# A change to a kernel

A Trainium2 kernel in raw Bass. Each change is traced through the code before it is run; then its result is given, and at the end why.

## The inputs

From the reference program:

~~~python
D_MODEL = 1024
BATCH = 1
SEQ = 1024
DEPTH = 1
CHUNK = 64
HEAD_DIM = 64
EPS = 1e-6
NEG_INF = -1e30
GDN_HEADS = D_MODEL // (2 * HEAD_DIM)
GDN_WIDTH = GDN_HEADS * HEAD_DIM
GDN_CONV = 4
SWA_Q_HEADS = D_MODEL // (2 * HEAD_DIM)
SWA_KV_HEADS = SWA_Q_HEADS // 4
SWA_WIDTH = SWA_Q_HEADS * HEAD_DIM
SWA_KV_WIDTH = SWA_KV_HEADS * HEAD_DIM
SWA_WINDOW = 128
SWA_WIN_CHUNKS = -(-SWA_WINDOW // CHUNK)
REL_BUCKETS = 32
REL_MAX_DIST = 128
MIX_WIDTH = GDN_WIDTH + SWA_WIDTH
IN_SIZES = (GDN_WIDTH, GDN_WIDTH, GDN_WIDTH, GDN_WIDTH, GDN_HEADS, GDN_HEADS, SWA_WIDTH, SWA_KV_WIDTH, SWA_KV_WIDTH)
IN_WIDTH = 4 * GDN_WIDTH + 2 * GDN_HEADS + SWA_WIDTH + 2 * SWA_KV_WIDTH
PEER_HEADS = 8
PEER_NKEYS = 128
PEER_EXPERTS = PEER_NKEYS * PEER_NKEYS
PEER_TOPK = 16
PEER_KEY_HALF = 128
PEER_BLOCK = 128
PLE_DIM = 256
kernel_name = 'hybrid_gdn_swa_peer_block'
_drawn_inputs = setup_inputs
def setup_inputs(seed: int = 0) -> dict:
    key = jax.random.key(seed)
    ks = jax.random.split(key, 21)
    f32 = jnp.float32
    L = DEPTH
    def nrm(k, shape, scale):
        return jax.random.normal(k, shape, f32) * scale
    def gain(k, shape):
        return 1.0 + 0.05 * jax.random.normal(k, shape, f32)
    return {
        'x': nrm(ks[0], (BATCH, SEQ, D_MODEL), 1.0),
        'p': nrm(ks[1], (DEPTH, BATCH, SEQ, PLE_DIM), 1.0),
        'g_mix': gain(ks[2], (L, D_MODEL)),
        'w_in': nrm(ks[3], (L, D_MODEL, IN_WIDTH), D_MODEL ** -0.5),
        'gdn_conv_w': nrm(ks[4], (L, GDN_CONV, 3 * GDN_WIDTH), GDN_CONV ** -0.5),
        'gdn_a_log': jnp.log(jax.random.uniform(ks[5], (L, GDN_HEADS), f32, 1.0, 16.0)),
        'gdn_dt_bias': jnp.log(jnp.expm1(jax.random.uniform(ks[6], (L, GDN_HEADS), f32, 1e-3, 0.1))),
        'gdn_norm_g': gain(ks[7], (L, HEAD_DIM)),
        'swa_q_norm_g': gain(ks[8], (L, HEAD_DIM)),
        'swa_k_norm_g': gain(ks[9], (L, HEAD_DIM)),
        'swa_sinks': nrm(ks[10], (L, SWA_Q_HEADS), 0.5),
        'rel_bias': nrm(ks[11], (REL_BUCKETS, SWA_Q_HEADS), 0.1),
        'w_out': nrm(ks[12], (L, MIX_WIDTH, D_MODEL), MIX_WIDTH ** -0.5),
        'g_ffn': gain(ks[13], (L, D_MODEL)),
        'peer_w_query': nrm(ks[14], (L, D_MODEL, PEER_HEADS * 2 * PEER_KEY_HALF), D_MODEL ** -0.5),
        'peer_sub_keys': nrm(ks[15], (L, 2, PEER_HEADS, PEER_NKEYS, PEER_KEY_HALF), PEER_KEY_HALF ** -0.5),
        'peer_u': nrm(ks[16], (L, PEER_EXPERTS, D_MODEL), D_MODEL ** -0.5),
        'peer_v': nrm(ks[17], (L, PEER_EXPERTS, D_MODEL), 0.3),
        'g_ple': gain(ks[18], (L, D_MODEL)),
        'ple_w_gate': nrm(ks[19], (L, D_MODEL, D_MODEL), D_MODEL ** -0.5),
        'ple_w_proj': nrm(ks[20], (L, PLE_DIM, D_MODEL), PLE_DIM ** -0.5),
    }
def setup_inputs(seed=0):
    import zlib
    import numpy as np
    out = dict(_drawn_inputs(seed))
    spreads = {}
    factors = {'swa_q_norm_g': 5.724,
     'swa_k_norm_g': 5.395,
     'swa_sinks': 8.0,
     'rel_bias': 3.615,
     'g_ple': 6.711}
    for name, (base, spread) in spreads.items():
        noise = np.random.default_rng([zlib.crc32(name.encode()), seed]).standard_normal(out[name].shape)
        drawn = base * np.exp(spread * noise) if base else spread * noise
        out[name] = __import__('jax').numpy.asarray(drawn.astype(out[name].dtype))
    for name, factor in factors.items():
        out[name] = (out[name] * factor).astype(out[name].dtype)
    return out
~~~

## The kernel

This version passes the check below. Parts that the changes do not touch are left out, as marked.

~~~python
from contextlib import ExitStack
import numpy as np
import concourse.bass as bass
from concourse import mybir
ALU = mybir.AluOpType
ACT = mybir.ActivationFunctionType
AX = mybir.AxisListType
F32 = mybir.dt.float32
U32 = mybir.dt.uint32
P = 128
D = 1024
DC = D // P
SEQ = 1024
NT = SEQ // P
# ... lines 15 to 20 left out
TOKW = 2832 - QKV
# ... lines 22 to 28 left out
RELS = 320
PLE = 256
PH = 8
NKEYS = 128
TOPK = 16
NHH = 2 * PH
SLOTS = PH * TOPK
G = 8
NG = SLOTS // G
QCOL = 256
NQ = PH * 2 * 128 // QCOL
# ... lines 40 to 51 stand in the diff
    n = np.abs(rel)
    large = exact + (np.log(np.maximum(n, 1) / exact) / np.log(REL_MAX_DIST / exact) * (half - exact)).astype(np.int32)
    return (rel > 0).astype(np.int32) * half + np.where(n < exact, n, np.minimum(large, half - 1)).astype(np.int32)
def constants():
    c = np.zeros((P, C_ALL), np.float32)
    i = np.arange(P)
    row, col = i[:, None], i[None, :]
# ... lines 59 to 65 left out
    for l in range(LEVELS):
        at = C_LEVEL + l * P
        c[:, at:at + P] = (row >> (l + 1) == col >> (l + 1)) & ((col >> l) & 1 == 1) & ((row >> l) & 1 == 0)
    w = np.arange(WIN)[None, :]
    seen = np.where(row < CHUNK, w < 2 * CHUNK, w >= CHUNK)
# ... lines 71 to 76 stand in the diff
                 swa_sinks, rel_bias, w_out, g_ffn, peer_w_query, peer_sub_keys, peer_u, peer_v, g_ple, ple_w_gate,
# ... lines 78 to 80 left out
    sub_keys, table_u, table_v = peer_sub_keys[0], peer_u[0], peer_v[0]
# ... lines 82 to 86 left out
    with ExitStack() as ctx:
        def signal(name):
            return ctx.enter_context(nc.semaphore(name))
# ... lines 90 to 123 left out
        c_pT_ready = signal("c_pT_ready")
# ... lines 125 to 138 stand in the diff
        v_landed = [signal(f"v_landed{u}") for u in range(G)]
        weights_ready = signal("weights_ready")
        diag_ready = signal("diag_ready")
# ... lines 142 to 145 left out
        vector_front = signal("vector_front")
        qkv_loaded = signal("qkv_loaded")
# ... lines 148 to 197 left out
        scores_ready = signal("scores_ready")
# ... lines 199 to 219 left out
        xb_ready = signal("xb_ready")
        vector_step = signal("vector_step")
        wait_carrier = signal("wait_carrier")
        def sb(where, name, shape, dt=F32):
            return where.enter_context(nc.sbuf_tensor(name, shape, dt))
        bank = [ctx.enter_context(nc.psum_tensor(f"bank{i}", [P, 512], F32)) for i in range(6)]
        acc = ctx.enter_context(nc.psum_tensor("expert_sum", [P, D], F32))
        cst = sb(ctx, "constants", [P, C_ALL])
        ident = cst[:, C_ID:C_ID + P]
# ... lines 229 to 240 left out
        with ExitStack() as a_ctx:
# ... lines 242 to 249 left out
            a_cv = [sb(a_ctx, f"conv_sum{u}", [P, SEQ]) for u in range(2)]
# ... lines 251 to 275 stand in the diff
            vcur = sb(b_ctx, "values_here", [P, P])
        def part(kb, cols):
            return arena[:, int(kb * KB):int(kb * KB) + cols]
# ... lines 279 to 287 left out
        amT = part(37.25, 8 * P).rearrange("p (s n) -> p s n", n=P)
# ... lines 289 to 295 stand in the diff
        nwT, u_sb, v_new, o_inter = knT, part(27.25, GW), part(29.25, GW), part(0, GW)
# ... lines 297 to 302 left out
        h1 = part(11.25, D)
        n2T = part(15.25, D).rearrange("p (c n) -> p c n", n=P)
        h_junk = part(0, D)
        qr = [part(19.25 + u, QCOL) for u in range(2)]
# ... lines 307 to 313 stand in the diff
        ctop = part(7, SLOTS).rearrange("p (h k) -> p h k", k=TOPK)
        cidx = part(7.5, SLOTS).rearrange("p (h k) -> p h k", k=TOPK).bitcast(U32)
        chalf = part(8, SLOTS).rearrange("p (h k) -> p h k", k=TOPK).bitcast(U32)
        chalf_f = part(8.5, 2 * SLOTS).rearrange("p (f s) -> p f s", f=2)
        e_half = part(9.5, 2 * SLOTS).rearrange("p (f s) -> p f s", f=2)
# ... lines 319 to 360 left out
        def _(sp):
# ... lines 362 to 364 left out
            with nc.allow_non_contiguous_dma("vectors of parameters, a few KB, loaded once"):
                sp.dma_start(g_mix_c[:], g_mix[0].rearrange("(c p) -> p c", p=P)).then_inc(g_mix_loaded, 16)
                w_in_v = w_in.rearrange("(c p) n -> p c n", p=P)
                for n in range(3):
                    cols = slice(n * 512, min(n * 512 + 512, TOKW))
# ... lines 370 to 413 left out
            sp.dma_start(bias_t[:], bass.AP(tensor=rel_dram.tensor, offset=WIN - 1 - CHUNK,
                                            ap=[[RELS - 1, P], [P * RELS, NH], [1, WIN]])).then_inc(bias_loaded, 16)
# ... lines 416 to 419 left out
            def experts_store(t):
                sp.wait_ge(h2_ready, (t + 1) * 2)
                sp.dma_start(h2_dram[bass.ds(t * P, P), :], h2_sb[:]).then_inc(h2_stored, 16)
            def front_loads(t):
                at = bass.ds(t * P, P)
                sp.wait_ge(vector_front, t)
                sp.sem_inc(wait_carrier)
                sp.dma_start(qkv_in, conv_dram.rearrange("(c p) n -> p c n", p=P)[:, :, at]).then_inc(qkv_loaded, 16)
                sp.dma_start(tokp, tok_dram[at, :]).then_inc(tok_loaded, 16)
                for i in range(NQ):
# ... lines 430 to 434 left out
                    if i >= 2:
                        sp.wait_ge(query_mm, t * NQ + i - 1)
# ... lines 437 to 444 left out
            sp.wait_ge(vector_front, NT)
            sp.wait_ge(h2_stored, 16 * (NT - 2))
            sp.dma_start(g_ple_b, g_ple.broadcast_to([P, D])).then_inc(c_gain_loaded, 16)
# ... lines 448 to 458 left out
            for u in range(2):
# ... lines 460 to 504 stand in the diff
                return nc.scalar.activation(out_, in_, func, **kw)
# ... lines 506 to 510 left out
            def token_out(t, u, more=True):
                act.wait_ge(a_nT_ready, (t + u + 1) * 2)
                nc.scalar.copy(a_nT[:, :, bass.ds((t + u) * P, P)], a_nTt[u][:]).then_inc(a_nT_copied, 1)
                for n, width in enumerate((512, 512, TOKW - 1024)):
# ... lines 515 to 517 left out
                    nc.scalar.copy(a_tok[u][:, n * 512:n * 512 + width], bank[2 + n][:, 0:width]).then_inc(a_tok_ready, 1)
# ... lines 519 to 530 left out
            def channel_pair(ct):
                for u in range(2):
                    for half in range(2):
                        act.wait_ge(a_channels_mm, (ct + u) * 2 + half + 1)
                        nc.scalar.copy(a_in[u][:, CONV - 1 + half * 512:CONV - 1 + half * 512 + 512],
                                            bank[2 * u + half][:, :]).then_inc(a_in_ready, 1)
# ... lines 537 to 540 left out
            for b in range(4):
                act.wait_ge(keys_T, b + 1)
                half, h0 = b // 2, (b % 2) * 4
                nc.scalar.copy(keysT[:].rearrange("p (h f) n -> p f h n", f=2)[:, half, h0:h0 + 4, :],
                               bank[4 + b % 2][:, :].rearrange("p (h n) -> p h n", n=P)).then_inc(keysT_ready, 1)
            for h in range(NH):
                act.wait_ge(rel_mm, h + 1)
                nc.scalar.copy(rel_rows[:, h, :], bank[4 + h % 2][:, 0:RELS]).then_inc(rel_rows_ready, 1)
# ... lines 549 to 606 left out
            def piece8(t):
# ... lines 608 to 620 left out
                nc.scalar.copy(mixT[:, 0:4, :].rearrange("p s n -> p (s n)"), bank[0][:, :]).then_inc(mix_ready, 1)
# ... lines 622 to 632 left out
            def piece11(t):
                act.wait_ge(av_mm, t + 1)
                nc.scalar.copy(mixT[:, 4:8, :].rearrange("p s n -> p (s n)"), bank[5][:, :]).then_inc(mix_ready, 1)
# ... lines 636 to 639 left out
            def normed_T(t):
                for i in range(2):
                    act.wait_ge(n2_T, 2 * t + i + 1)
                    nc.scalar.copy(n2T[:, 4 * i:4 * i + 4, :].rearrange("p s n -> p (s n)"), bank[2 + i][:, :]).then_inc(n2T_ready, 1)
            def query_pair(t, pair):
                for u in range(2):
                    act.wait_ge(query_mm, NQ * t + 2 * pair + u + 1)
                    nc.scalar.copy(qr[u], bank[4 - u][:, 0:QCOL]).then_inc(qr_ready, 1)
                for u in range(2):
                    act.wait_ge(qr_T, NQ * t + 2 * pair + u + 1)
                    nc.scalar.copy(qrT[u].rearrange("p s n -> p (s n)"),
                                   bank[(5, 2)[u]][:, 0:QCOL]).then_inc(qrT_ready, 1)
                for u in range(2):
                    act.wait_ge(score_mm, NQ * t + 2 * pair + u + 1)
                    at = 2 * (2 * pair + u)
                    nc.scalar.copy(scores[:, at:at + 2, :].rearrange("p s n -> p (s n)"),
                                   bank[u][:, 0:QCOL]).then_inc(scores_ready, 1)
            def piece_gate(t, cols=slice(0, SLOTS)):
                act.wait_ge(gate_arg, 1 if cols.stop == EARLY * G else t + 2)
                f(gate_new[:, cols], gate_new[:, cols], ACT.Exp).then_inc(gate_exp, 1)
            pieces = [lambda t: (piece0(t), piece1(t)), decays_of, lambda t: (piece2(t), piece3(t)),
                      lambda t: (level(t, 1), level(t, 2)), lambda t: (level(t, 3), level(t, 4)), piece6,
                      lambda t: (attention_norm(t), piece8(t)), lambda t: (piece9(t), piece10(t)),
# ... lines 663 to 690 stand in the diff
                else:
# ... lines 692 to 701 left out
            def gate_half(k, n):
                act.wait_ge(h1_mm, 2 * NT + 2 * k + n + 1)
                act.wait_ge(c_gated, k)
# ... lines 705 to 711 stand in the diff
                elif g == NG - 1:
                    pass
# ... lines 714 to 716 left out
                else:
# ... lines 718 to 724 stand in the diff
                gate_half(NT - 1, n)
        @block.tensor
        def _(pe):
            def mm(out_, lhsT, rhs, start=True, stop=True, **kw):
                return nc.tensor.matmul(out_, lhsT, rhs, start=start, stop=stop, **kw)
# ... lines 730 to 739 left out
            def project_tile(t, u):
                first = isinstance(t, int) and t + u == 0
# ... lines 742 to 784 left out
            for h in range(NH):
                if h >= 2:
                    pe.wait_ge(rel_rows_ready, h - 1)
                mm(bank[4 + h % 2][:, 0:RELS], rel_sb[:, h:h + 1].broadcast_to([REL_BUCKETS, P]),
                   cst[0:REL_BUCKETS, C_REL:C_REL + RELS]).then_inc(rel_mm, 1)
# ... lines 790 to 793 left out
            pe.wait_ge(a_in_ready, QKV // P * 2)
            def piece0(t):
                pe.wait_ge(vector_front, t)
                pe.wait_ge(qkv_loaded, (t + 1) * 16)
                for c in range(QKV // P):
                    last = turn(bank[c // 4][:, (c % 4) * P:(c % 4) * P + P], qkv_in[:, c, :])
                    if c % 4 == 3:
                        last.then_inc(qkv_tok, 1)
# ... lines 802 to 944 left out
            def piece12(t):
                fill(2)
                pe.wait_ge(xb_ready, t + 1)
# ... lines 948 to 953 left out
            def query_pair(t, pair):
                n = NQ * t + 2 * pair
                for u in range(2):
                    fill(1)
                    pe.wait_ge(wq_loaded[u], 8 * (QKV // P) + 16 * (NQ // 2) * t + 16 * pair + 16)
                    for c in range(DC):
                        last = mm(bank[4 - u][:, 0:QCOL], n2T[:, c, :], wq[u][:, c, :], c == 0, c == DC - 1)
                    last.then_inc(query_mm, 1)
                for u in range(2):
                    fill(1)
                    pe.wait_ge(qr_ready, n + u + 1)
                    for s in range(2):
                        last = turn(bank[(5, 2)[u]][:, s * P:s * P + P], qr[u][:, s * P:s * P + P])
                    last.then_inc(qr_T, 1)
                for u in range(2):
                    fill(1)
                    pe.wait_ge(qrT_ready, n + u + 1)
                    pe.wait_ge(scores_ready, n - 1 + u if pair else NQ * t)
                    for s in range(2):
                        last = mm(bank[u][:, s * P:s * P + P], qrT[u][:, s, :], keysT[:, 2 * (2 * pair + u) + s, :])
                    last.then_inc(score_mm, 1)
            pieces = [piece0, piece1, lambda t: (piece2(t), piece3(t)), lambda t: (level(t, 1), level(t, 2)),
                      lambda t: (level(t, 3), level(t, 4)), lambda t: (piece6(t), piece7(t, 0), piece7(t, 1)), piece8,
                      lambda t: (piece9(t), piece10(t)), lambda t: (piece11(t), project_out(1)),
                      lambda t: (piece12(t), query_pair(t, 0)), lambda t: query_pair(t, 1), lambda t: query_pair(t, 2),
                      lambda t: query_pair(t, 3), lambda t: None, lambda t: None]
            def add_h1(t):
                pe.wait_ge(h2_ready, t * 2)
# ... lines 982 to 1011 stand in the diff
# ... lines 1012 to 1014 left out
            def turn_rows(k):
                pe.wait_ge(xb_ready, NT + k + 1)
# ... lines 1017 to 1021 left out
            def gate(k, n):
# ... lines 1023 to 1028 left out
            def project_p(k, n):
                pe.wait_ge(c_pT_ready, k + 1)
                for c in range(PLE // P):
                    last = mm(bank[(5, 2)[n]][:, :], c_pT[:, c, :], wp_sb[:, c, n * 512:n * 512 + 512],
                              c == 0, c == PLE // P - 1)
# ... lines 1034 to 1041 stand in the diff
                if g == NG - 1:
                    turn_p(NT - 1)
                elif g % 2:
                    turn_p(k)
                    turn_rows(k)
                    gate(k, 0)
                elif g:
# ... lines 1049 to 1056 stand in the diff
            for n in range(2):
                gate(NT - 1, n)
        @block.vector
        def _(dve):
            v = nc.vector
            counted = [0]
            def steps(t):
                counted[0] += 1
                return counted[0]
# ... lines 1066 to 1071 left out
            with dve.Fori(0, NT // 2) as pair:
                t = pair * 2
                for u in range(2):
                    dve.wait_ge(row_squares, t + u + 1)
                    mean_to_ms(a_rs[:, u:u + 1], a_ss[:, u:u + 1], D).then_inc(mean_square, 1)
# ... lines 1077 to 1079 left out
                    v.tensor_scalar(a_n[u][:], a_x[u][:], a_rs[:, u:u + 1], None, ALU.mult).then_inc(a_n_ready, 1)
                    for i in range(2):
                        dve.wait_ge(a_turned, (t + u) * 2 + i + 1)
                        v.tensor_tensor(a_nTt[u][:, 4 * i:4 * i + 4, :], bank[i][:, :].rearrange("p (c n) -> p c n", n=P),
                                             per_head(g_mix_c[:, 4 * i:4 * i + 4], 4, P), ALU.mult).then_inc(a_nT_ready, 1)
            dve.wait_ge(taps_loaded, 16 * CONV)
            with dve.Fori(0, QKV // P // 2) as pair:
                ct = pair * 2
                for u in range(2):
                    dve.wait_ge(a_in_ready, (ct + u + 1) * 2)
                    for k in range(CONV):
                        tap = conv_c[:, k, bass.ds(ct + u, 1)]
                        if k == 0:
                            ins = v.tensor_scalar(a_cv[u][:], a_in[u][:, k:k + SEQ], tap, None, ALU.mult)
                        else:
                            dve.wait_ge(a_conv_sum, (ct + u) * CONV + k)
                            ins = v.scalar_tensor_tensor(a_cv[u][:], a_in[u][:, k:k + SEQ], tap, a_cv[u][:], ALU.mult, ALU.add)
                        ins.then_inc(a_conv_sum, 1)
# ... lines 1098 to 1306 left out
            def top16(t, values, tops, indices):
                first = slice(0, 8)
# ... lines 1309 to 1314 left out
                dve.sem_inc(wait_carrier)
# ... lines 1316 to 1320 left out
                dve.sem_inc(wait_carrier)
# ... lines 1322 to 1326 left out
                dve.sem_inc(wait_carrier)
# ... lines 1328 to 1332 left out
                dve.sem_inc(wait_carrier)
# ... lines 1334 to 1337 left out
            def best_pair(t, pair):
                dve.wait_ge(scores_ready, NQ * t + 2 * pair + 2)
                dve.sem_inc(wait_carrier)
# ... lines 1341 to 1343 left out
                for i in both:
                    last = v.tensor_tensor(cand[:, i, :].rearrange("p (a b) -> p a b", b=TOPK),
                                           vtop[:, 2 * i, :].unsqueeze(2).broadcast_to([P, TOPK, TOPK]),
                                           vtop[:, 2 * i + 1, :].unsqueeze(1).broadcast_to([P, TOPK, TOPK]), ALU.add)
                last.then_inc(vector_step, 1)
                dve.wait_ge(vector_step, steps(t))
                dve.sem_inc(wait_carrier)
# ... lines 1351 to 1356 stand in the diff
                for half in range(2):
                    if half == 0:
                        ins = v.tensor_scalar(chalf[:, hs, :], cidx[:, hs, :], 4, None, ALU.logical_shift_right)
                    else:
                        ins = v.tensor_scalar(chalf[:, hs, :], cidx[:, hs, :], TOPK - 1, None, ALU.bitwise_and)
                    ins.then_inc(vector_step, 1)
# ... lines 1363 to 1387 stand in the diff
                dve.wait_ge(gate_exp, 1 if h1 == 2 else t + 2)
                v.reduce_sum(g_sum[:, h0:h1], by_head, AX.X).then_inc(vector_step, 1)
                dve.wait_ge(vector_step, steps(t))
                v.reciprocal(g_inv[:, h0:h1], g_sum[:, h0:h1]).then_inc(vector_step, 1)
                dve.wait_ge(vector_step, steps(t))
                v.tensor_tensor(by_head, by_head, per_head(g_inv[:, h0:h1], h1 - h0, TOPK), ALU.mult).then_inc(signal_done, 1)
            pieces = [lambda t: (piece0(t), piece1(t)), decays_of, lambda t: (piece2(t), piece3(t)),
                      lambda t: (level(t, 1), level(t, 2)), lambda t: (level(t, 3), level(t, 4)),
                      lambda t: (level(t, 5), piece7(t, 0), piece7(t, 1)), lambda t: (attention_norm(t), piece8(t)),
# ... lines 1397 to 1451 stand in the diff
                if q == 1:
                    best_pair(0, 2)
# ... lines 1454 to 1467 stand in the diff
                dve.wait_ge(root, 5 * NT + k + 1)
# ... lines 1469 to 1471 left out
                v.scalar_tensor_tensor(c_n, ple_rows(k), c_rs, g_ple_b, ALU.mult, ALU.mult).then_inc(xb_ready, 1)
# ... lines 1473 to 1475 left out
            def result(k):
# ... lines 1477 to 1479 left out
                for n in range(2):
                    half = slice(n * 512, n * 512 + 512)
                    last = v.tensor_tensor(c_o[k % 2][:, half], c_e[:, half], bank[(5, 2)[n]][:, :], ALU.mult)
                last.then_inc(c_gated, 1)
                dve.wait_ge(c_gated, k + 1)
# ... lines 1485 to 1493 stand in the diff
                    normed_rows(0)
                elif g % 2:
                    if k:
                        result(k - 1)
# ... lines 1498 to 1504 stand in the diff
_INS = ["x", "p", "g_mix", "w_in", "gdn_conv_w", "gdn_a_log", "gdn_dt_bias", "gdn_norm_g", "swa_q_norm_g", "swa_k_norm_g",
# ... lines 1506 to 1520 left out
~~~

## The check

Each version is built for the chip and then run in the instruction-level simulator with its race detector on. The run must end, and the outputs must be finite and agree with the reference within bounds. A version can fail by a data race, a semaphore race, a deadlock, NaN or inf, wrong values, a read of memory that it has not written, or a refusal by the build. The simulator fills memory that was never written with NaN and refuses most reads of bytes that still belong to an earlier tile.

## Change 1, to the kernel above

~~~diff
--- before.py
+++ after.py
@@ -40,12 +40,17 @@
 LEAST = -3.0e38
 NP = NT * NG
 EARLY = 2 * TOPK // G
+B = 64
+NB = P // B
+PAIRS = G // NB
+GP = G // 2
 C_ID, C_TRIL, C_BLOCK, C_ONES, C_CH0, C_CH1 = (P * i for i in range(6))
 C_LEVEL = 6 * P
 C_WIN = C_LEVEL + LEVELS * P
 C_IOTA = C_WIN + WIN
 C_REL = C_IOTA + TOPK
-C_ALL = C_REL + RELS
+C_REP = C_REL + RELS
+C_ALL = C_REP + B
 def t5_bucket(rel):
     half = REL_BUCKETS // 2
     exact = half // 2
@@ -71,6 +76,7 @@
     c[:, C_WIN:C_WIN + WIN] = np.where(seen, 0.0, MASKED)
     c[:, C_IOTA:C_IOTA + TOPK] = np.arange(TOPK)
     rel = np.arange(RELS) - (WIN - 1)
+    c[:, C_REP:C_REP + B] = row % B == col[:, :B]
     c[:REL_BUCKETS, C_REL:C_REL + RELS] = t5_bucket(rel)[None, :] == np.arange(REL_BUCKETS)[:, None]
     return c
 def block_kernel(nc, x, p, g_mix, w_in, gdn_conv_w, gdn_a_log, gdn_dt_bias, gdn_norm_g, swa_q_norm_g, swa_k_norm_g,
@@ -125,14 +131,17 @@
         c_proj_mm = signal("c_proj_mm")
         c_gated = signal("c_gated")
         gelu = signal("gelu")
-        ids_taken = signal("ids_taken")
-        first_ids_ready = signal("first_ids_ready")
-        first_ids_taken = signal("first_ids_taken")
-        inputs_ready = signal("inputs_ready")
+        eid_ready = signal("eid_ready")
+        ids_mm = signal("ids_mm")
+        ids_ready = signal("ids_ready")
+        first_gates = signal("first_gates")
+        gates_mm = signal("gates_mm")
+        gates_out = signal("gates_out")
+        rows_mm = signal("rows_mm")
+        rows_ready = signal("rows_ready")
         h2_stored = signal("h2_stored")
         h1_added = signal("h1_added")
         h2_ready = signal("h2_ready")
-        group_ids_ready = signal("group_ids_ready")
         u_used = signal("u_used")
         u_landed = [signal(f"u_landed{u}") for u in range(G)]
         v_used = signal("v_used")
@@ -251,25 +260,24 @@
             a_out = [sb(a_ctx, f"conv_out{u}", [P, SEQ]) for u in range(2)]
         with ExitStack() as b_ctx:
             KB = 256
-            arena = sb(b_ctx, "arena", [P, 49 * KB + 64])
+            arena = sb(b_ctx, "arena", [P, 45 * KB + 64])
             wq = [sb(b_ctx, f"w_query{u}", [P, DC, QCOL]) for u in range(2)]
             u_ring = sb(b_ctx, "u_rows", [P, G, D])
             v_ring = sb(b_ctx, "v_rows", [P, G, D])
             xb_new = sb(b_ctx, "ffn_in_new", [P, D])
-            xb = sb(b_ctx, "ffn_in", [P, D])
-            diag = sb(b_ctx, "weight_diagonals", [P, G, P])
+            xb = sb(b_ctx, "ffn_in", [P, NB, D])
+            diag = sb(b_ctx, "weight_diagonals", [P, 2, G, B])
             h2_sb = xb_new
             w_out_sb = sb(b_ctx, "w_out_sb", [P, DC, D])
             keysT = sb(b_ctx, "keys_by_channel", [P, NHH, P])
             g_ffn_b = sb(b_ctx, "g_ffn_rows", [P, D])
             eid_new = sb(b_ctx, "expert_id_new", [P, SLOTS])
-            eid = sb(b_ctx, "expert_id", [P, SLOTS], U32)
+            eid = sb(b_ctx, "expert_id", [P, 2, SLOTS], U32)
             gate_new = sb(b_ctx, "gate_new", [P, SLOTS])
-            gate = sb(b_ctx, "gate", [P, SLOTS])
-            hid = sb(b_ctx, "hidden", [P, SLOTS])
-            gel = sb(b_ctx, "gelu", [P, SLOTS])
-            act_w = sb(b_ctx, "expert_weight", [P, SLOTS])
-            ids = sb(b_ctx, "group_ids", [P, 4, G], U32)
+            gate = sb(b_ctx, "gate", [P, 2, SLOTS])
+            hid = sb(b_ctx, "hidden", [P, 2, G])
+            gel = sb(b_ctx, "gelu", [P, 2, G])
+            act_w = sb(b_ctx, "expert_weight", [P, 2, G])
             state = sb(b_ctx, "gdn_state", [P, 4, HD])
             kwin = sb(b_ctx, "key_window", [P, WIN])
             vprev = sb(b_ctx, "values_before", [P, P])
@@ -289,7 +297,7 @@
         square = part(37.25, 8 * P)
         qkT = part(41.25, 8 * P).rearrange("p (s n) -> p s n", n=P)
         gdiag = part(41.25, 8 * P).rearrange("p (s n) -> p s n", n=P)
-        mixT = part(45.25, 8 * P).rearrange("p (s n) -> p s n", n=P)
+        mixT = part(37.25, 8 * P).rearrange("p (s n) -> p s n", n=P)
         invT = part(11.25, 8 * P).rearrange("p (s n) -> p s n", n=P)
         step_x = part(15.25, 8 * P).rearrange("p (s n) -> p s n", n=P)
         inv = decT
@@ -307,7 +315,7 @@
         qrT = [part(21.25 + u, QCOL).rearrange("p (s n) -> p s n", n=P) for u in range(2)]
         scores = part(25.25, NHH * P).rearrange("p (s n) -> p s n", n=P)
         cand = part(33.25, PH * 256).rearrange("p (h n) -> p h n", n=256)
-        onehot = part(41.25, 2 * D).rearrange("p (h k a) -> p h k a", h=PH, k=TOPK)
+        onehot = part(41.25, D).rearrange("p (h k a) -> p h k a", h=PH // 2, k=TOPK)
         vtop = part(4, NHH * TOPK).rearrange("p (s k) -> p s k", k=TOPK)
         itop = part(5, NHH * TOPK).rearrange("p (s k) -> p s k", k=TOPK).bitcast(U32)
         itop_f = part(6, NHH * TOPK).rearrange("p (s k) -> p s k", k=TOPK)
@@ -460,45 +468,32 @@
                 sp.wait_ge(rows_stored[u], 16 * NT)
         @block.gpsimd
         def _(pool):
-            def take_ids(t):
-                pool.wait_ge(vector_front, t + 1)
-                pool.sem_inc(wait_carrier)
-                nc.gpsimd.tensor_copy(eid[:], eid_new[:]).then_inc(ids_taken, 1)
-                pool.wait_ge(ids_taken, t + 1)
+            def id_of(q, j):
+                e, g = divmod(q, NG)
+                return eid[:, e % 2, g * G + j:g * G + j + 1]
             def gather_u(q, pair):
                 if q:
                     pool.wait_ge(u_used, (q - 1) * G + 2 * pair + 2)
                     pool.sem_inc(wait_carrier)
                 for j in range(2 * pair, 2 * pair + 2):
                     nc.gpsimd.indirect_dma_start(
-                        u_ring[:, j, :], None, table_u, bass.IndirectOffsetOnAxis(ids[:, q % 4, j:j + 1], 0)).then_inc(u_landed[j], 16)
+                        u_ring[:, j, :], None, table_u, bass.IndirectOffsetOnAxis(id_of(q, j), 0)).then_inc(u_landed[j], 16)
             def gather_v(q, pair):
                 if q:
-                    pool.wait_ge(v_used, (q - 1) * G + 2 * pair + 2)
+                    pool.wait_ge(v_used, (q - 1) * PAIRS + pair + 1)
                     pool.sem_inc(wait_carrier)
                 for j in range(2 * pair, 2 * pair + 2):
                     nc.gpsimd.indirect_dma_start(
-                        v_ring[:, j, :], None, table_v, bass.IndirectOffsetOnAxis(ids[:, q % 4, j:j + 1], 0)).then_inc(v_landed[j], 16)
-            pool.wait_ge(first_ids_ready, 1)
-            nc.gpsimd.tensor_copy(eid[:, 0:EARLY * G], eid_new[:, 0:EARLY * G]).then_inc(first_ids_taken, 1)
-            pool.wait_ge(first_ids_taken, 1)
+                        v_ring[:, j, :], None, table_v, bass.IndirectOffsetOnAxis(id_of(q, j), 0)).then_inc(v_landed[j], 16)
             for q in range(NP):
                 e, g = divmod(q, NG)
-                late = g == 0 and e > 0
-                if late:
-                    for pair in range(G // 2):
-                        gather_v(q - 1, pair)
-                if late or q == EARLY:
-                    take_ids(e)
-                nc.gpsimd.tensor_copy(ids[:, q % 4, :], eid[:, g * G:g * G + G]).then_inc(group_ids_ready, 1)
-                pool.wait_ge(group_ids_ready, q + 1)
-                pool.sem_inc(wait_carrier)
-                for pair in range(G // 2):
-                    if q and not late:
-                        gather_v(q - 1, pair)
+                if q == 0 or q == EARLY or (e and g == 0):
+                    pool.wait_ge(ids_ready, 1 if q == 0 else e + 2)
+                    pool.sem_inc(wait_carrier)
+                for pair in range(PAIRS):
                     gather_u(q, pair)
-            for pair in range(G // 2):
-                gather_v(NP - 1, pair)
+                for pair in range(PAIRS):
+                    gather_v(q, pair)
         @block.scalar
         def _(act):
             def f(out_, in_, func, **kw):
@@ -663,28 +658,47 @@
                       lambda t: (piece11(t), piece12(t)), lambda t: (normed_T(t), query_pair(t, 0)),
                       lambda t: query_pair(t, 1), lambda t: query_pair(t, 2), lambda t: query_pair(t, 3),
                       lambda t: None, piece_gate]
+            def take_ids(t, n, cols):
+                act.wait_ge(ids_mm, n)
+                nc.scalar.copy(eid[:, t % 2, cols], bank[4][:, cols]).then_inc(ids_ready, 1)
+            def take_gates(t, n, cols):
+                act.wait_ge(gates_mm, n)
+                nc.scalar.copy(gate[:, t % 2, cols], bank[5][:, cols]).then_inc(gates_out, 1)
+            def take_rows(t):
+                for b in range(NB):
+                    if t:
+                        act.wait_ge(u_used, t * SLOTS - NB + b + 1)
+                    for n in range(2):
+                        act.wait_ge(rows_mm, 2 * NB * t + 2 * b + n + 1)
+                        nc.scalar.copy(xb[:, b, n * 512:n * 512 + 512], bank[2 * b + n][:, :]).then_inc(rows_ready, 1)
             def experts(q):
-                cols = (q % NG) * G
-                act.wait_ge(u_used, q * G + G)
-                f(gel[:, cols:cols + G], hid[:, cols:cols + G], ACT.Gelu).then_inc(gelu, 1)
-                act.wait_ge(weights_ready, q + 1)
-                for j in range(G):
-                    if q:
-                        act.wait_ge(v_used, (q - 1) * G + j + 1)
-                    f(diag[:, j, :], ident, ACT.Copy, scale=act_w[:, cols + j:cols + j + 1]).then_inc(diag_ready, 1)
+                for half in range(2):
+                    cols = slice(half * GP, half * GP + GP)
+                    act.wait_ge(u_used, q * G + cols.stop)
+                    f(gel[:, q % 2, cols], hid[:, q % 2, cols], ACT.Gelu).then_inc(gelu, 1)
+            first, rest, whole = slice(0, EARLY * G), slice(EARLY * G, SLOTS), slice(0, SLOTS)
             for piece in pieces[:9]:
                 piece(0)
             normed_T(0)
-            for pair in range(3):
+            for pair in range(4):
                 query_pair(0, pair)
-            piece_gate(0, slice(0, EARLY * G))
-            query_pair(0, 3)
-            for q in range(1, (NT - 1) * NG):
-                experts(q - 1)
+            take_rows(0)
+            piece_gate(0, first)
+            take_ids(0, 1, first)
+            take_gates(0, 1, first)
+            for q in range((NT - 1) * NG):
+                experts(q)
                 if q == 1:
-                    piece_gate(0, slice(EARLY * G, SLOTS))
+                    piece_gate(0, rest)
+                    take_ids(0, 2, rest)
+                    take_gates(0, 2, rest)
                 for i in front_piece(q):
                     pieces[i](q // NG + 1)
+                if q % NG == NG - 2:
+                    take_ids(q // NG + 1, q // NG + 3, whole)
+                    take_gates(q // NG + 1, q // NG + 3, whole)
+                if q % NG == NG - 1:
+                    take_rows(q // NG + 1)
             def gate_norm(k):
                 if k == NT - 1:
                     act.wait_ge(h2_ready, 2 * NT)
@@ -705,7 +719,7 @@
                 f(c_e[:, n * 512:n * 512 + 512], bank[3 + n][:, :], ACT.Sigmoid).then_inc(c_gate, 1)
             act.wait_ge(vector_front, NT)
             for g in range(NG):
-                experts((NT - 1) * NG + g - 1)
+                experts((NT - 1) * NG + g)
                 k = (g - 1) // 2
                 if g == 0:
                     gate_norm(0)
@@ -718,7 +732,6 @@
                     if k + 1 < NT - 1:
                         gate_norm(k + 1)
                     gate_half(k, 1)
-            experts(NP - 1)
             gate_norm(NT - 1)
             gate_T(NT - 1)
             for n in range(2):
@@ -982,30 +995,65 @@
                 for n in range(2):
                     last = mm(acc[:, n * 512:n * 512 + 512], ident, h1[:, n * 512:n * 512 + 512], True, False)
                 last.then_inc(h1_added, 1)
+            def to_pairs(dst, src, cols):
+                for b in range(NB):
+                    for s in range(NB):
+                        last = mm(dst[s * B:s * B + B, cols.start + b:cols.stop:NB], ident[:, b * B:b * B + B],
+                                  src[:, cols.start + s:cols.stop:NB])
+                return last
+            def ids_to_pairs(n, cols):
+                pe.wait_ge(eid_ready, n)
+                to_pairs(bank[4], eid_new, cols).then_inc(ids_mm, 1)
+            def gates_to_pairs(cols):
+                to_pairs(bank[5], gate_new, cols).then_inc(gates_mm, 1)
+            def rows_to_pairs(t):
+                pe.wait_ge(xb_ready, t + 1)
+                pe.wait_ge(scores_ready, NQ * (t + 1))
+                for b in range(NB):
+                    for n in range(2):
+                        for s in range(NB):
+                            last = mm(bank[2 * b + n][s * B:s * B + B, :], ident[:, b * B:b * B + B],
+                                      xb_new[:, n * 512:n * 512 + 512])
+                        last.then_inc(rows_mm, 1)
             def expert_slots(q):
                 t, g = divmod(q, NG)
                 if g == 0:
                     add_h1(t)
-                for j in range(G):
-                    pe.wait_ge(v_landed[j], (q + 1) * 16)
-                    pe.wait_ge(diag_ready, q * G + j + 1)
+                for pair in range(PAIRS):
+                    for b in range(NB):
+                        pe.wait_ge(v_landed[pair * NB + b], (q + 1) * 16)
+                    pe.wait_ge(diag_ready, 2 * q + (pair * NB) // GP + 1)
                     for n in range(2):
-                        last = mm(acc[:, n * 512:n * 512 + 512], diag[:, j, :], v_ring[:, j, n * 512:n * 512 + 512],
-                                  False, g == NG - 1 and j == G - 1)
+                        for b in range(NB):
+                            last = mm(acc[b * B:b * B + B, n * 512:n * 512 + 512], diag[:, q % 2, pair * NB + b, :],
+                                      v_ring[:, pair * NB + b, n * 512:n * 512 + 512], False,
+                                      g == NG - 1 and pair == PAIRS - 1)
                     last.then_inc(v_used, 1)
-                    yield
-            slots = iter(())
             def fill(n):
-                for _ in range(n):
-                    next(slots, None)
+                pass
             pe.wait_ge(rel_rows_ready, NH)
+            first, rest, whole = slice(0, EARLY * G), slice(EARLY * G, SLOTS), slice(0, SLOTS)
             for piece in pieces:
                 piece(0)
-            for q in range(1, (NT - 1) * NG):
-                slots = expert_slots(q - 1)
+            rows_to_pairs(0)
+            ids_to_pairs(1, first)
+            pe.wait_ge(first_gates, 1)
+            gates_to_pairs(first)
+            for q in range((NT - 1) * NG):
+                t = q // NG + 1
                 for i in front_piece(q):
-                    pieces[i](q // NG + 1)
-                fill(G)
+                    pieces[i](t)
+                if q == 1:
+                    ids_to_pairs(3, rest)
+                    pe.wait_ge(vector_front, 1)
+                    gates_to_pairs(rest)
+                if q % NG == NG - 2:
+                    ids_to_pairs(2 * t + 3, whole)
+                    pe.wait_ge(vector_front, t + 1)
+                    gates_to_pairs(whole)
+                if q % NG == NG - 1:
+                    rows_to_pairs(t)
+                expert_slots(q)
             def turn_p(k):
                 pe.wait_ge(rows_in[k % 2], ple_loaded(k))
                 pe.wait_ge(c_gated, k)
@@ -1034,8 +1082,6 @@
                 last.then_inc(c_proj_mm, 1)
             pe.wait_ge(vector_front, NT)
             for g in range(NG):
-                slots = expert_slots((NT - 1) * NG + g - 1)
-                fill(G)
                 if g == 1:
                     pe.wait_ge(c_w_loaded, 32)
                 k = (g - 1) // 2
@@ -1049,8 +1095,7 @@
                     project_p(k, 0)
                     project_p(k, 1)
                     gate(k, 1)
-            slots = expert_slots(NP - 1)
-            fill(G)
+                expert_slots((NT - 1) * NG + g)
             for n in range(2):
                 project_p(NT - 1, n)
             turn_rows(NT - 1)
@@ -1351,6 +1396,7 @@
                 top16(t, [cand[:, i, :] for i in both], [ctop[:, i, :] for i in both], [cidx[:, i, :] for i in both])
             def pick(t, h0, nh):
                 hs, cols = slice(h0, h0 + nh), slice(h0 * TOPK, (h0 + nh) * TOPK)
+                fill(2)
                 key_numbers = itop_f[:, 2 * h0:2 * (h0 + nh), :]
                 v.tensor_copy(key_numbers, itop[:, 2 * h0:2 * (h0 + nh), :]).then_inc(vector_step, 1)
                 dve.wait_ge(vector_step, steps(t))
@@ -1363,25 +1409,26 @@
                     dve.wait_ge(vector_step, steps(t))
                     v.tensor_copy(chalf_f[:, half, cols], chalf[:, hs, :].rearrange("p h k -> p (h k)")).then_inc(vector_step, 1)
                     dve.wait_ge(vector_step, steps(t))
-                    v.tensor_tensor(onehot[:, hs].rearrange("p h k a -> p (h k) a"),
+                    v.tensor_tensor(onehot[:, 0:nh].rearrange("p h k a -> p (h k) a"),
                                     cst[:, C_IOTA:C_IOTA + TOPK].unsqueeze(1).broadcast_to([P, nh * TOPK, TOPK]),
                                     chalf_f[:, half, cols].unsqueeze(2).broadcast_to([P, nh * TOPK, TOPK]),
                                     ALU.is_equal).then_inc(vector_step, 1)
                     dve.wait_ge(vector_step, steps(t))
                     by_half = key_numbers.rearrange("p (h f) k -> p f h k", f=2)[:, half]
-                    v.tensor_tensor(onehot[:, hs], onehot[:, hs], by_half.unsqueeze(2).broadcast_to([P, nh, TOPK, TOPK]),
+                    v.tensor_tensor(onehot[:, 0:nh], onehot[:, 0:nh], by_half.unsqueeze(2).broadcast_to([P, nh, TOPK, TOPK]),
                                     ALU.mult).then_inc(vector_step, 1)
                     dve.wait_ge(vector_step, steps(t))
-                    v.reduce_sum(e_half[:, half, cols], onehot[:, hs].rearrange("p h k a -> p (h k) a"),
+                    v.reduce_sum(e_half[:, half, cols], onehot[:, 0:nh].rearrange("p h k a -> p (h k) a"),
                                  AX.X).then_inc(vector_step, 1)
                     dve.wait_ge(vector_step, steps(t))
-                dve.wait_ge(ids_taken, t)
+                if t:
+                    dve.wait_ge(ids_mm, t + 1)
                 ins = v.scalar_tensor_tensor(eid_new[:, cols], e_half[:, 0, cols], float(NKEYS), e_half[:, 1, cols],
                                              ALU.mult, ALU.add)
-                ins.then_inc(first_ids_ready if h0 == 0 else vector_step, 1)
-                if h0:
-                    dve.wait_ge(vector_step, steps(t))
+                ins.then_inc(eid_ready, 1)
             def gates(t, h0, h1, signal_done):
+                if t:
+                    dve.wait_ge(gates_mm, t + 1)
                 by_head = gate_new[:, h0 * TOPK:h1 * TOPK].rearrange("p (h k) -> p h k", k=TOPK)
                 v.tensor_tensor(by_head, ctop[:, h0:h1, :], ctop[:, h0:h1, 0:1].broadcast_to([P, h1 - h0, TOPK]),
                                 ALU.subtract).then_inc(gate_arg, 1)
@@ -1397,55 +1444,54 @@
                       lambda t: (piece9(t), piece10(t)), lambda t: (residual(t, 0), residual(t, 1), piece12(t)),
                       lambda t: None, lambda t: best_pair(t, 0), lambda t: best_pair(t, 1), lambda t: best_pair(t, 2),
                       lambda t: (best_pair(t, 3), pick(t, 0, 4)), lambda t: (pick(t, 4, 4), gates(t, 0, PH, vector_front))]
-            def publish(t):
-                dve.wait_ge(vector_front, t + 1)
-                dve.wait_ge(u_used, t * SLOTS)
-                v.tensor_copy(xb[:], xb_new[:]).then_inc(inputs_ready, 1)
-                dve.wait_ge(inputs_ready, t + 1)
-            def publish_gate(t):
-                dve.wait_ge(weights_ready, t * NG)
-                v.tensor_copy(gate[:], gate_new[:]).then_inc(vector_step, 1)
-                dve.wait_ge(vector_step, steps(t))
-            def expert_weights(q):
-                cols = slice((q % NG) * G, (q % NG) * G + G)
-                dve.wait_ge(gelu, q + 1)
-                v.tensor_tensor(act_w[:, cols], gel[:, cols], gate[:, cols], ALU.mult).then_inc(weights_ready, 1)
+            def expert_weights(q, half):
+                e, g = divmod(q, NG)
+                cols = slice(half * GP, half * GP + GP)
+                dve.wait_ge(gelu, 2 * q + half + 1)
+                v.tensor_tensor(act_w[:, q % 2, cols], gel[:, q % 2, cols], gate[:, e % 2, g * G + cols.start:g * G + cols.stop],
+                                ALU.mult).then_inc(weights_ready, 1)
+                dve.wait_ge(weights_ready, 2 * q + half + 1)
+                if q >= 2:
+                    dve.wait_ge(v_used, (q - 2) * PAIRS + (half + 1) * PAIRS // 2)
+                v.tensor_tensor(diag[:, q % 2, cols, :], cst[:, C_REP:C_REP + B].unsqueeze(1).broadcast_to([P, GP, B]),
+                                act_w[:, q % 2, cols].unsqueeze(2).broadcast_to([P, GP, B]), ALU.mult).then_inc(diag_ready, 1)
             def expert_dots(q):
+                e, g = divmod(q, NG)
+                if g == 0:
+                    dve.wait_ge(gates_out, e + 2 if e else 1)
+                if q == EARLY:
+                    dve.wait_ge(gates_out, 2)
                 for j in range(G):
+                    if g == 0 and j < NB:
+                        dve.wait_ge(rows_ready, 2 * NB * e + 2 * j + 2)
                     dve.wait_ge(u_landed[j], (q + 1) * 16)
-                    col = (q % NG) * G + j
-                    v.tensor_tensor_reduce(u_ring[:, j, :], u_ring[:, j, :], xb[:], 1.0, 0.0, ALU.mult, ALU.add,
-                                           hid[:, col:col + 1]).then_inc(u_used, 1)
-                    yield
-            dots = iter(())
+                    v.tensor_tensor_reduce(u_ring[:, j, :], u_ring[:, j, :], xb[:, j % NB, :], 1.0, 0.0, ALU.mult, ALU.add,
+                                           hid[:, q % 2, j:j + 1]).then_inc(u_used, 1)
+            def second_half(q):
+                yield
+                expert_weights(q, 1)
+                yield
+            pending = iter(())
             def fill(n):
                 for _ in range(n):
-                    next(dots, None)
+                    next(pending, None)
             def experts_out(t):
-                dve.wait_ge(v_used, (t + 1) * SLOTS)
+                dve.wait_ge(v_used, (t + 1) * SLOTS // NB)
+                if t < NT - 1:
+                    dve.wait_ge(rows_mm, 2 * NB * (t + 2))
                 for n in range(2):
                     v.tensor_copy(h2_sb[:, n * 512:n * 512 + 512], acc[:, n * 512:n * 512 + 512]).then_inc(h2_ready, 1)
-            def begin(q):
-                fill(2)
-                if q:
-                    expert_weights(q - 1)
-                e, g = divmod(q, NG)
-                if e and g == 0:
-                    publish_gate(e)
-                if e and g == 1:
-                    experts_out(e - 1)
             for piece in pieces[:10]:
                 piece(0)
             best_pair(0, 0)
             pick(0, 0, 2)
-            gates(0, 0, 2, vector_step)
-            dve.wait_ge(vector_step, steps(0))
-            v.tensor_copy(xb[:], xb_new[:])
-            v.tensor_copy(gate[:, 0:EARLY * G], gate_new[:, 0:EARLY * G]).then_inc(vector_step, 1)
-            dve.wait_ge(vector_step, steps(0))
+            gates(0, 0, 2, first_gates)
             for q in range((NT - 1) * NG):
-                dots = expert_dots(q)
-                begin(q)
+                expert_dots(q)
+                expert_weights(q, 0)
+                pending = second_half(q)
+                if q and q % NG == 0:
+                    experts_out(q // NG - 1)
                 if q == 0:
                     best_pair(0, 1)
                     pick(0, 2, 2)
@@ -1454,14 +1500,9 @@
                     best_pair(0, 3)
                     pick(0, 4, 4)
                     gates(0, 2, PH, vector_front)
-                    dve.wait_ge(vector_front, 1)
-                    v.tensor_copy(gate[:, EARLY * G:SLOTS], gate_new[:, EARLY * G:SLOTS]).then_inc(inputs_ready, 1)
-                    dve.wait_ge(inputs_ready, 1)
                 for i in front_piece(q):
                     pieces[i](q // NG + 1)
-                fill(G)
-                if q % NG == NG - 1:
-                    publish(q // NG + 1)
+                fill(2)
             def normed_rows(k):
                 dve.wait_ge(row_squares, 2 * NT + k + 1)
                 mean_to_ms(c_rs, c_ss, D).then_inc(mean_square, 1)
@@ -1485,9 +1526,11 @@
                 v.tensor_tensor(c_o[k % 2], c_o[k % 2], ple_rows(k), ALU.add).then_inc(c_out_ready, 1)
             for g in range(NG):
                 q = (NT - 1) * NG + g
-                dots = expert_dots(q)
-                begin(q)
-                fill(G)
+                expert_dots(q)
+                expert_weights(q, 0)
+                if g == 0:
+                    experts_out(NT - 2)
+                expert_weights(q, 1)
                 k = (g - 1) // 2
                 if g == 0:
                     dve.wait_ge(c_gain_loaded, 16)
@@ -1498,7 +1541,6 @@
                     take_pT(k)
                 elif k + 1 < NT - 1:
                     normed_rows(k + 1)
-            expert_weights(NP - 1)
             experts_out(NT - 1)
             normed_rows(NT - 1)
             result(NT - 1)
~~~

### Trace

1. The diff, in order.
- Constants: `B = 64`, `NB = 2`, `PAIRS = 4`, `GP = 4`; `C_REP` adds 64 columns to `cst`.
- Semaphores: id and input signals are replaced by `eid_ready`, `ids_mm`, `ids_ready`, `first_gates`, `gates_mm`, `gates_out`, `rows_mm`, `rows_ready`.
- Buffers: `arena` shrinks by 4 KiB; `xb`, `eid`, `gate`, `hid`, `gel`, `act_w`, `diag` are reshaped; `ids` goes.
- `mixT` moves to 37.25; `onehot` is halved.
- Pool: indices come from `eid`; u then v of one q.
- Scalar: `take_ids`, `take_gates`, `take_rows`; `experts(q)` in two halves.
- Tensor: `to_pairs` into banks 4 and 5, `rows_to_pairs` into banks 0 to 3, 64-column expert matmuls.
- Vector: `pick`, `gates`, `diag` built here, `experts_out` moved to g = 0.

2. Space in bytes per partition: arena -4096, `xb` +4096, `diag` 0, `eid` +512, `gate` +512, three small tiles -448 each, `ids` -128, constants +256. The sum is -192. `onehot` spans 41.25 to 45.25, inside 45 KB plus 64 columns.

3. Does the pairing compute the same sum? `to_pairs` gives dst[s*64+i, 2m+b] = src[b*64+i, 2m+s]. `rows_to_pairs` gives bank[2b+n][s*64+i] = row b*64+i. Thus slot j holds tokens of block j%2, matched by `xb[:, j % NB, :]`. `diag` is act_w where p%64 equals the column, so the matmul into `acc[b * B:b * B + B]` adds both halves into the right token. Ids below 16384 times an identity entry are exact in fp32. Values agree.

4. Do the start flags damage data? Each `to_pairs` matmul starts a group over part of a bank. The Trainium skill on PSUM says the first flag clears bits, not data, and nothing accumulates afterwards there. `acc` is started by `add_h1` over all 128 partitions and each bank, then accumulated with start False. Output starts 0 and 64 are legal column tiles.

5. Counts for ids. `eid_ready`: picks (0,0,2), (0,2,2), (0,4,4) give 3, then two per tile. PE waits 1, 3, then 2t+3, which is 5 at t=1. `ids_mm`: 1, 2, then t+2; scalar waits q//NG+3 = 3 at q=14. Pool waits 1, 2 at q=4 and e+2 = 3 at q=16. `pick(1)` waits `ids_mm` 2 before overwriting `eid_new`. Gates count likewise, with `gates_out` 1, 2, 3. All agree.

6. Rows. `rows_mm` and `rows_ready` rise four per tile. Vector waits 4e+2j+2, so block 1 at e=0 needs 4. `take_rows(1)` waits `u_used` 127 and 128, the last dots of each block. `experts_out(0)` waits `rows_mm` 8 before overwriting `h2_sb`, which is `xb_new`; that covers `rows_to_pairs(1)`.

7. Expert slots. For q=0, pairs 0 and 1 wait `diag_ready` 1, pairs 2 and 3 wait 2; vector posts halves in that order. At q=2, reuse of half 0 waits `v_used` 2, half 1 waits 4. At q=127 PE waits 255 and 256. `gather_v(1, 0)` waits `v_used` 1; `gather_u(1, 0)` waits `u_used` 2. `hid` is rewritten only after vector waited for both gelu halves two steps earlier; `gel` is rewritten by scalar only after `u_used` of q, posted behind vector's earlier product. The `experts_out` wait of 64 per tile matches 16 times 4.

8. Deadlock at the start? PE runs `query_pair(0, 3)`, then `rows_to_pairs(0)` needing 8 scores; scalar now runs all four query pairs first. Vector posts `eid_ready` 1, `gate_arg` 1, waits `gate_exp` 1; scalar gives it, and `first_gates` frees PE. No cycle. In tile 0 at q=1 scalar takes ids before `front_piece(1)` while PE issues them after it. If piece 0 alone runs there, PE needs only `vector_front` 1 and the load, so no cycle follows.

9. Bank reuse. `rest` into banks 4 and 5 at q=1 follows `expert_slots(0)`, whose diagonals need `gates_out` 1, behind scalar's earlier copies. `whole` follows PE waits on `qr_ready` and `qrT_ready` in the query pairs. Banks 0 to 3 for rows are freed by `scores_ready` and the same waits.

10. Can `piece0(2)` write banks 0 to 2 while `take_rows(1)` still reads? It waits `vector_front` 2, posted before the rows are copied, and `qkv_loaded`. `expert_slots(15)` does not imply `rows_ready`. If `front_piece(16)` held piece 0, nothing printed would order the two. If piece 0 comes at g=1 or later, `expert_slots(16)` lies between, and its diagonals need vector's wait on `rows_ready` 8. `front_piece` is left out, and so are the lines that decide this.

11. The same function decides the wait at q%NG = 14 for eid 2t+3: with the last piece at g=15, scalar and PE would block before vector's gelu. The old PE and scalar loops began at q=1, so `front_piece(0)` must be empty; the rest cannot be read off.

12. `mixT` at 37.25 shares bytes with `square`, `amT` and the end of `cand`. `cand` is written after scores, hence after the output projection has read `mixT`. Whether `square` and `amT` are finished at `piece8` rests on left-out lines.

13. Tail: `expert_slots` follows the gates at each g; vector's `normed_rows(0)` at g=0 precedes PE's `turn_rows(0)` at g=1, and `result(k-1)` follows the scalar gate of the earlier step. No cycle appears.

14. Every printed count closes. The riskiest new access is scalar's read of banks 0 to 2 in `take_rows` against the next `piece0`; it closes through `expert_slots` and vector's `rows_ready` wait if that piece starts after g=0. A hang at q=14 is the next risk. No fault is shown by the printed lines, so a pass is the forecast, held moderately.

Verdict before the run: it passes the check (chance of passing: 57 in 100).

### Result

The version failed with a data race.

~~~text
PsumBankConflict: PSUM bank conflict (core 0): PE WRITE(bank0) and the earlier Activation READ(bank0) both use PSUM bank 0, partitions 0-31, and nothing orders them: the earlier instruction is Activation instruction #321 and engine PE is only synchronized with Activation instructions through #320.
Prior Instruction I-9257 : ACT TensorCopy wait:S[rows_mm]>=5 out=[dt.float32@ffn_in_set:[[2048, 128], [1, 512]]] in=[dt.float32@bank0_set:[[512, 128], [1, 512]]]  update:S[rows_ready]++1
Current Instruction I-12855 :  PE Matmult wait:S[qkv_loaded]>=48 out=[dt.float32@bank0_set:[[512, 128], [1, 128]]] in=[dt.float32@constants_set:[[2128, 128], [1, 128]], dt.float32@arena_set:[[11584, 128], [1, 128]]] start_tensor_calc=True stop_tensor_calc=True is_transpose=True tile_size=(128, 128) tile_position=(0, 0) 
~~~

## Trying a fix

Step 10 found this. `rows_mm` >= 5 marks `take_rows(1)` reading `bank0`; `qkv_loaded` >= 48 marks `piece0(2)` writing it, so `front_piece(16)` likely holds piece 0. PE needs the four `rows_ready` posts per earlier tile before `piece0` reuses the row banks.

~~~diff
--- before.py
+++ after.py
@@ -809,4 +809,5 @@
                 pe.wait_ge(vector_front, t)
                 pe.wait_ge(qkv_loaded, (t + 1) * 16)
+                pe.wait_ge(rows_ready, 2 * NB * t)
                 for c in range(QKV // P):
                     last = turn(bank[c // 4][:, (c % 4) * P:(c % 4) * P + P], qkv_in[:, c, :])
~~~

At t = 2 the wait is for 8, covering all four copies of `take_rows(1)` and, by scalar order, the earlier id and gate copies from banks 4 and 5. Those copies need `rows_to_pairs(1)` and dots through 128, none of which waits on `piece0(2)`, so no cycle appears. No buffer grows. In the tail, `expert_slots(112)` already orders the banks. What remains is a later fault in left-out lines that this stop hid. Chance of passing: 83 in 100.

The patched version passed the check.

The run confirms that ordering `piece0(t)` behind the copies of `take_rows(t - 1)` removes the conflict and brings no deadlock; the patched version was not run on a chip. The place of piece 0 follows from the failed run: the tile 2 pieces start at q=16, and after `expert_slots(16)` the pair would have been ordered, as step 10 says, so `front_piece(16)` holds piece 0, although its lines are left out. The patch cures the fault. It gives up any overlap of those copies, bank 3's included, with the transposes. A wait before each bank's first transpose would also do.

## Why change 1 failed

The rule is in the message and in the Trainium skill's PSUM page: a TensorE write and a ScalarE read of one bank and quadrant must be ordered. That page measures errors and wrong read data, so a chip would be exposed to harm (not run). Before the change `publish` copied `xb_new` to `xb` in SBUF, so no rows passed through banks 0 to 3.

The trace in hindsight. Step 10 named the exact pair and rightly said "`expert_slots(15)` does not imply `rows_ready`", but step 14 closed it on the condition "if that piece starts after g=0". That condition was never tested against the printed lists.

The tensor and vector lists each hold 15 entries, and the last vector entry posts `vector_front`. PE waits for `vector_front` t+1, and scalar for `gates_mm`, at `q % NG == NG - 2`, which is g=14. Step 11 itself saw that a last piece at g=15 would block. At one entry per step, 15 entries ending by g=14 put piece 0 at g=0; only a doubled step could avoid it. Joined, steps 10 and 11 left either the race or the hang as the leading risk, unless a step from q=16 on is doubled.

The empty `front_piece(0)` that step 11 inferred concerns only the steps of tile 0, where vector still finishes tile 0 at q=0 and q=1. There the 15 entries must fit into q=1 to q=14, so some step holds two; that does not show where piece 0 falls at q=16.

The hang of step 11 and the `mixT` doubt of step 12 do not appear in the patched version, which leaves those lines as they are. The counts in steps 2, 5, 6 and 7 hold.

To carry over. When a change routes new data through PSUM banks that a later pipeline stage also writes, check on every tile boundary that the stage's first write to each bank and quadrant is ordered, directly or through other waits, after the last read of the new data there. Use printed list lengths and deadlines to place that write before closing the question on its position.
